# A change to a kernel

A Trainium2 kernel in raw Bass. Each change is traced through the code before it is run; then its result is given, and at the end why.

## The inputs

From the reference program:

~~~python
D_MODEL = 1024
BATCH = 1
SEQ = 1024
DEPTH = 1
PLE_DIM = 256
MIX_WIDTH = D_MODEL
POOL_WIDTH = MIX_WIDTH // 2
POOL_WINDOWS = (2, 4, 8, 16)
N_POOL_GROUPS = len(POOL_WINDOWS)
POOL_GROUP = POOL_WIDTH // N_POOL_GROUPS
HEAD_DIM = 64
ATTN_WIDTH = MIX_WIDTH - POOL_WIDTH
N_Q_HEADS = ATTN_WIDTH // HEAD_DIM
N_KV_HEADS = 2
GQA_GROUP = N_Q_HEADS // N_KV_HEADS
KV_WIDTH = N_KV_HEADS * HEAD_DIM
IN_WIDTH = POOL_WIDTH + ATTN_WIDTH + 2 * KV_WIDTH
WINDOW = 128
BLOCK = 128
D_FF = 4 * D_MODEL
LN_EPS = 1e-5
DEEPNORM_ALPHA = (2 * DEPTH) ** 0.25
DEEPNORM_BETA = (8 * DEPTH) ** -0.25
NEG_INF = -1e30
CHUNK = 64
N_PREV_CHUNKS = 8
BAND = (N_PREV_CHUNKS + 1) * CHUNK
H_A = 8
H_B = 8
W_A = H_A * HEAD_DIM
W_B = H_B * HEAD_DIM
W_MIX = W_A + W_B
W_IN = 3 * W_MIX
REL_CLIP = 128
SB_BLOCK = 128
D_FF_2 = 2816
CONV_WIDTH = 3
N_MOD = 6
EPS = 1e-6
_drawn_inputs = setup_inputs
def setup_inputs(seed=0):
    out = dict(first_inputs(seed))
    for name, value in second_inputs(seed + 1).items():
        if name != "x":
            out[name + "_2"] = value
    return out
def setup_inputs(seed=0):
    import zlib
    import numpy as np
    out = dict(_drawn_inputs(seed))
    spreads = {}
    factors = {'attn_sinks': 8.0, 'ln1_b': 2.676, 'b_ple_gate': 8.0, 'conv_b_2': 5.569}
    for name, (base, spread) in spreads.items():
        noise = np.random.default_rng([zlib.crc32(name.encode()), seed]).standard_normal(out[name].shape)
        drawn = base * np.exp(spread * noise) if base else spread * noise
        out[name] = __import__('jax').numpy.asarray(drawn.astype(out[name].dtype))
    for name, factor in factors.items():
        out[name] = (out[name] * factor).astype(out[name].dtype)
    return out
~~~

## The kernel

This version passes the check below. Parts that the changes do not touch are left out, as marked.

~~~python
import concourse.bass as bass
from concourse import mybir
from contextlib import ExitStack
F32 = mybir.dt.float32
F32R = mybir.dt.float32r
I32 = mybir.dt.int32
ALU = mybir.AluOpType
ACT = mybir.ActivationFunctionType
ds = bass.ds
P = 128
D = 1024
S = 1024
KT = D // P
RT = S // P
HB = 512
# ... lines 16 to 22 left out
WA = 5
# ... lines 24 to 42 left out
        rows, at = [], list(loads)
# ... lines 44 to 50 left out
        per = [at[0] - loads[0], at[1] - loads[1]]
# ... lines 52 to 58 left out
SEG = stream_table()
class Chain:
    def __init__(self, eng, sem):
        self.eng, self.sem, self.base, self.n, self.at = eng, sem, 0, 0, None
    def enter(self, i, per, first=0):
        self.base += self.n - first * per
        self.at, self.per, self.n = i, per, 0
    def leave(self, times):
        assert self.n == self.per, (self.n, self.per)
        self.base, self.at, self.n = self.base + times * self.per, None, 0
    def link(self, ins):
        ins.then_inc(self.sem, 1)
        self.n += 1
        if self.at is None:
            self.eng.wait_ge(self.sem, self.base + self.n)
        else:
            self.eng.wait_ge(self.sem, self.at * self.per + (self.base + self.n))
def build(nc, x, p, w_in, w_pool, pool_scale, attn_sinks, w_out, ln1_g, ln1_b, w_ff1, w_ff2,
# ... lines 77 to 83 left out
    with ctx:
        ctx.enter_context(nc.allow_non_contiguous_dma("per-feature vectors go to partitions"))
        def sem(name):
            return ctx.enter_context(nc.semaphore(name))
# ... lines 88 to 94 left out
        KB = 1024
        R_T = region(64 * KB)
        R_A = region(32 * KB)
        R_H = region(32 * KB)
        R_M = region(32 * KB)
        R_S = region(20 * KB)
        R_W = region(10 * KB)
        R_B = region(26 * KB + 64)
# ... lines 103 to 114 left out
        rows2 = place("rows2", [P, RT, D], F32, R_H)
# ... lines 116 to 125 left out
        att1.append(dict(att1[0], q=(place("q_hi1b", [P, S], F32R, R_H + 24 * KB),
                                     place("q_lo1b", [P, S], F32R, R_H + 28 * KB))))
        att2 = [qkv_set("2a", R_M, R_M + 8 * KB), qkv_set("2b", R_A, R_A + 8 * KB)]
# ... lines 129 to 160 left out
        sums = place("sums", [P, 2, S], F32, R_B + 8 * KB)
# ... lines 162 to 167 left out
        NA = WA * P
        prob2 = place("prob2", [P, 2, NA], F32, R_B)
# ... lines 170 to 216 left out
        rinv = small("rinv", [P, 16])
# ... lines 218 to 225 left out
        pd = ctx.enter_context(nc.psum_tensor("pd", [P, 2, 2 * HB], F32))
        pt = ctx.enter_context(nc.psum_tensor("pt", [P, 4, HB], F32))
# ... lines 228 to 232 left out
        split_hi = sem("split_hi")
        w_ready = sem("w_ready")
        tile_done = sem("tile_done")
        m_rows = sem("m_rows")
        t_free = sem("t_free")
        x_used = sem("x_used")
        m_free = sem("m_free")
        tp_done = sem("tp_done")
# ... lines 241 to 246 stand in the diff
        jb_lo = sem("jb_lo")
        loads = sem("loads")
        mid_out = sem("mid_out")
        mid_in = sem("mid_in")
        x_in = [sem("x_in0"), sem("x_in1")]
        x_back = [sem(f"x_back{r}") for r in range(RT)]
        base_consts = sem("base_consts")
        consts = sem("consts")
# ... lines 255 to 263 left out
        s_done = sem("s_done")
        nm_ready = sem("nm_ready")
# ... lines 266 to 269 left out
        pv_done = sem("pv_done")
# ... lines 271 to 283 left out
        o_done = sem("o_done")
# ... lines 285 to 344 left out
        TILE = {n: SEG[n]["tile"] for n in SEG}
# ... lines 346 to 353 left out
            n_ += k
        BSTEPS = [(hh, qt, c) for qt in range(8) for c in range(1 + (qt > 3)) for hh in range(2)]
        NB = len(BSTEPS)
        NS = 4 * NB
        def stick_step(z):
            hh, qt, c = BSTEPS[z % NB]
            nt = qt - 3 if c else min(qt + 1, 4)
            return z // NB, hh, qt, c, nt, 0 if c else qt + 1 - nt
# ... lines 362 to 367 stand in the diff
        JOBS2 = [("V", 0), ("V", 1), ("Q", 0), ("Q", 1), ("K", 0), ("K", 1), ("T", 0), ("T", 1)]
        NJ1, NJ2, NL2 = len(JOBS1), len(JOBS2), 6
        def job_plan(jobs, before, steps, total):
            work = [(e, kind, half, k) for e, (kind, half) in enumerate(jobs) if kind != "T" for k in range(KT)]
            parts = [[] for _ in range(total)]
            rest = work[before:]
            for g, w in enumerate(rest):
                parts[g * steps // len(rest)].append(w)
            for e, (kind, half) in enumerate(jobs):
# ... lines 377 to 385 stand in the diff
        def step1(g):
# ... lines 387 to 394 stand in the diff
            seg = SEG[name]
            u, slot, load, t = seg["rows"][c]
            def val(per, base):
                return base if i is None else i * per + base
            if u == "M":
                j = sum(r_[0] == "M" for r_ in seg["rows"][:c])
                hi, lo = mv_hi[:, j % 4, :], mv_lo[:, j % 4, :]
                free = (m_rows, val(8, 8 * CH[name])) if j == 0 else None
# ... lines 403 to 405 left out
            else:
                T = TILE[name] + t
                nk = 10 if name == "gate" else 8
                hi = st_hi[:, T % 2, 0:nk, :].rearrange("p k n -> p (k n)")
                lo = st_lo[:, T % 2, 0:nk, :].rearrange("p k n -> p (k n)")
                free = (tile_done, val(seg["tiles"], T - 1))
# ... lines 412 to 428 left out
        def _(sp):
# ... lines 430 to 487 left out
            def ff_units(name, i, i0):
                m, t = 0, 0 if name == "ffa" else 3
                for c, (u, slot, _, _) in enumerate(SEG[name]["rows"]):
                    room(name, None if isinstance(i, int) else i, c)
                    sp.sem_inc(loads, 1)
# ... lines 493 to 515 left out
            def in2_load(name, base, i, c):
                _, slot, _, _ = SEG[name]["rows"][c]
# ... lines 518 to 520 left out
            for i in range(SEG["in2a"]["n"]):
                for c in range(SEG["in2a"]["units"]):
                    if (i, c) == (0, 3):
                        sp.wait_ge(back_cp, KT)
# ... lines 525 to 536 left out
            def up_load(name, i, c, base, t, m):
                _, slot, _, _ = SEG[name]["rows"][c]
                room(name, i, c)
                sp.sem_inc(loads, 1)
# ... lines 541 to 566 left out
        def _(pool):
            def split(name, i, c):
# ... lines 569 to 575 left out
                if u == "M":
                    m = sum(r_[0] == "M" for r_ in seg["rows"][:c])
                    j, ch = m % 4, CH[name] + m // 4
                    if name == "out" and m == 0:
                        pool.wait_ge(s_done, 48)
                    if name == "out" and m >= 4:
                        if m == 4:
                            pool.wait_ge(pv_done, 64)
# ... lines 584 to 588 left out
                else:
                    T = TILE[name] + t
                    if name == "in2a" and (i, c) == (0, 2):
                        pool.wait_ge(tile_done, TILE["in2a"])
                        pool.wait_ge(ple_done, KT)
                    elif name in ("in2a", "in2b"):
                        w = T - TILE["in2a"] - 2
                        pool.wait_ge(jb_done, val(2 * NJ2, 4 * NJ1 + NJ2 * (w // 3) + 2 * (w % 3) + 2))
                    elif name == "in" and T >= 8:
                        pool.wait_ge(jb_done, NJ1 * (T - 7))
                    elif i is not None or T >= 2:
                        pool.wait_ge(tile_done, val(seg["tiles"], T - 1))
# ... lines 601 to 605 left out
                pool.tensor_tensor(hi.rearrange("p (k n) -> p k n", n=P), src.rearrange("p (k n) -> p k n", n=P),
                                   ones[:, :].unsqueeze(1).to_broadcast([P, nk, P]), ALU.mult).then_inc(split_hi, 1)
# ... lines 608 to 627 left out
            pool.sem_inc(base_consts, 1)
# ... lines 629 to 652 left out
        def _(pe):
            pe.wait_ge(base_consts, 1)
            def passes(out_ap, a_hi, a_lo, b_hi, b_lo, start, stop, check=False):
                pe.matmul(out_ap, a_hi, b_hi, start=start, stop=False, skip_group_check=check)
                pe.matmul(out_ap, a_hi, b_lo, start=False, stop=False, skip_group_check=check)
                return pe.matmul(out_ap, a_lo, b_hi, start=False, stop=stop, skip_group_check=check)
# ... lines 659 to 746 left out
            for half in range(2):
                for k in range(KT):
# ... lines 749 to 756 left out
                    last = passes(pd[:, 0, half * HB:(half + 1) * HB], st_hi[:, 0, k, :], st_lo[:, 0, k, :],
                                  actT_hi[:, k, half * HB:(half + 1) * HB],
                                  actT_lo[:, k, half * HB:(half + 1) * HB], k == 0, k == KT - 1, True)
            last.then_inc(tile_done, 1)
            def pool_mix(g):
# ... lines 762 to 765 left out
                for half in range(2):
                    last = passes(pt[:, half, :], pwr_hi[:, g, :], pwr_lo[:, g, :],
# ... lines 768 to 776 left out
            def product(bank, slot, half, k):
                return passes(pd[:, 0, bank * HB:(bank + 1) * HB], st_hi[:, slot, k, :], st_lo[:, slot, k, :],
                              actT_hi[:, k, half * HB:(half + 1) * HB], actT_lo[:, k, half * HB:(half + 1) * HB],
                              k == 0, k == KT - 1)
            def jobs1(j, part):
                for e, _, half, k in part:
                    if k == 0:
                        if half == 0:
                            pe.wait_ge(w_ready, 7 + j)
                        if j:
                            pe.wait_ge(jb_lo, NJ1 * j + e - 1)
                    last = product(half, j % 2, half, k)
                    if k == KT - 1:
                        last.then_inc(jb_done, 1)
            def jobs2(i, q, part):
                for e, kind, half, k in part:
# ... lines 793 to 810 stand in the diff
                if t:
                    tile(0, 0, t, 0, t)
                if t == 5:
                    pool_mix(3)
                elif 1 <= t <= 3:
                    pool_mix(t - 1)
            v_rows(5)
            pe.wait_ge(t_free, 6)
            for part in PLAN1[1]:
                jobs1(0, part)
            def nothing(s=0):
                pass
            def scores1(g):
                j, hh, qt, n = step1(g)
                (q_hi, q_lo), (k_hi, k_lo) = att1[j % 2]["q"], att1[j % 2]["k"]
                if g >= 2:
                    pe.wait_ge(nm_ready, g - 1)
                if hh == qt == 0:
                    pe.wait_ge(jb_lo, NJ1 * j + 2)
                b, k0 = slice(64 * hh, 64 * hh + 64), (qt + 1 - n) * P
                passes(pd[:, 1, g % 2 * HB:g % 2 * HB + n * P], q_hi[b, qt * P:(qt + 1) * P],
                       q_lo[b, qt * P:(qt + 1) * P], k_hi[b, k0:k0 + n * P],
                       k_lo[b, k0:k0 + n * P], True, True, True).then_inc(s_done, 1)
# ... lines 834 to 848 left out
            def outputs1(g):
                j, hh, qt, _ = step1(g)
# ... lines 851 to 855 left out
                if qt in (1, 4) and f:
                    pe.wait_ge(o_evac, 2 * f - (qt == 1))
# ... lines 858 to 879 left out
            pe.sem_inc(tile_done, 4)
            pe.sem_inc(o_done, 4)
            pe.sem_inc(o_head, 4)
            pe.sem_inc(pv_done, 64)
# ... lines 884 to 981 left out
            def back_tile(c):
                pe.wait_ge(xt_ready, c + 1 + (c == KT - 1))
# ... lines 984 to 1009 left out
            for c in range(KT - 1):
# ... lines 1011 to 1026 left out
            for half in range(2):
                if half:
                    pe.wait_ge(t_free, TILE["in2a"])
                for k in range(KT):
                    pe.wait_ge(mod_lo, 8 * half + k + 1)
                    alone("V", half, k)
                    alone("Q", half, k)
                    if (half, k) == (0, 1):
                        spread_rows(1)
            pe.wait_ge(w_ready, UN["in2a"] + 3)
            for half in range(2):
                pe.wait_ge(jb_hi, 4 * NJ1 + (3 if half else 1))
                for k in range(KT):
                    alone("K", half, k)
            for half in range(2):
                pe.wait_ge(jb_lo, 4 * NJ1 + 3 + half)
                for r in range(4):
# ... lines 1044 to 1062 stand in the diff
                    pe.wait_ge(pt_lo_s, N1 + z)
                for j in range(step2(z)[3]):
                    last = pe.transpose(ptT[:, j * P:(j + 1) * P], prob2[:, z % 2, j * P:(j + 1) * P], ident[:, :])
                last.then_inc(pt_done, 1)
            def outputs2(z):
                pair, hh, qt, n = step2(z)
# ... lines 1069 to 1079 stand in the diff
                              v[:, kt, :, hh, :], start=j == 0, stop=False, skip_group_check=True)
                    last = pe.matmul(o[:, 0:64], pT2_lo[:, z % 2, j * P:(j + 1) * P], v[:, kt, 0, hh, :],
# ... lines 1082 to 1096 stand in the diff
                if z0:
                    pe.wait_ge(b_stick, z0)
                if z0 % NB == 0:
                    pe.wait_ge(jb_lo, 4 * NJ1 + NL2 * (4 + pair) + 4)
                k0 = kt0 * P
                o = [pd[:, 1, hh * HB:hh * HB + nt * P] for hh in range(2)]
                for n, (q, k) in enumerate(((q_hi, k_hi), (q_hi, k_lo), (q_lo, k_hi))):
                    for hh in range(2):
                        b = slice(64 * hh, 64 * hh + 64)
                        last = pe.matmul(o[hh], q[b, qt * P:(qt + 1) * P], k[b, k0:k0 + nt * P], start=n == 0,
                                         stop=n == 2 and c == 1, skip_group_check=True)
                        if n == 2 and c == 1:
                            last.then_inc(b_s, 1)
                if c == 0:
                    for hh in range(2):
                        pe.matmul(o[hh][:, (nt - 1) * P:nt * P], ident_r[:, :], drop_r[:, :], start=False, stop=True,
                                  skip_group_check=True).then_inc(b_s, 1)
# ... lines 1114 to 1122 left out
            def outputs3(z):
                pair, hh, qt, c, nt, kt0 = stick_step(z)
                v = att2[pair % 2]["v"]
                if z % NB == 0:
                    pe.wait_ge(jb_lo, 4 * NJ1 + NL2 * (5 + pair))
                    if pair == 0:
                        pe.wait_ge(o_done, 8)
                if qt % 4 == c == 0 and half_of(z) >= 2:
# ... lines 1131 to 1163 left out
            def beside3(s):
                if s == 72:
                    pe.wait_ge(jb_lo, 4 * NJ1 + NL2 * 8)
# ... lines 1167 to 1199 left out
            pe.sem_inc(m_rows, 8)
            pe.sem_inc(tile_done, 24)
# ... lines 1202 to 1248 left out
        def _(act):
# ... lines 1250 to 1272 left out
            def to_actT(nk, k0=0):
                def f(b):
                    half, kt = b // nk, b % nk
                    return actT_hi[:, k0 + kt, half * HB:(half + 1) * HB]
                return f
            def tile_out(i, per, t, buf, func=ACT.Copy, **kw):
# ... lines 1279 to 1281 left out
                act.activation(buf[:, t % 2, :], pd[:, t % 2, :], func, **kw).then_inc(t_free, 1)
# ... lines 1283 to 1290 left out
                                   scale=pscale[:, t - 1:t]).then_inc(pool_out, 1)
            tile_out(0, 0, 5, evac_att)
            def stick_weight_hi(ends, q):
                for e, kind, half in ends:
                    u = next_unit(q, e) if kind != "T" and half else None
                    if u is not None:
                        hi, _, src, landed, _ = stick_unit(u)
                        act.wait_ge(*landed)
# ... lines 1299 to 1308 stand in the diff
                    elif kind == "T":
                        act.activation(kv["v"][:, 4 * half:4 * half + 4, 0, :, :],
                                       src.rearrange("p (r h c) -> p r h c", h=2, c=64), ACT.Copy).then_inc(jb_hi, 1)
                    elif kind == "Q":
                        act.activation(kv["q"][0][:, cols], src, ACT.Copy, scale=QSCALE).then_inc(jb_hi, 1)
                    else:
                        act.activation(kv["k"][0][:, cols], src, ACT.Copy).then_inc(jb_hi, 1)
            def value_hi(j):
                act.wait_ge(o_evac, 4 * j + 4)
                act.activation(actT_hi[:, 4 + j, :], o1T[:, j, :], ACT.Copy).then_inc(oc_hi, 1)
            def beside1(j, s):
                if j < 3:
                    job_hi(0, NJ1 * (j + 1), att1[(j + 1) % 2], ended(PLAN1[1][s]), None)
                elif s < 8 and s % 2 == 0:
                    if s == 0:
                        act.wait_ge(jb_done, 4 * NJ1)
                    act.activation(actT_hi[:, s // 2, :], ypool[:, s // 2, :], ACT.Copy).then_inc(yp_hi, 1)
                elif s in (8, 10, 12):
                    value_hi((s - 8) // 2)
            def exps1(g):
                n, s = step1(g)[3] * P, g % 16
                act.wait_ge(nm_ready, g + 1)
# ... lines 1331 to 1334 left out
            def parts1(g):
                qt, n = step1(g)[2:]
                f = g // 8
                act.wait_ge(pt_done, g + 1)
                if f:
                    act.wait_ge(ov_done, 7 * (f - 1) + min(qt + 1, 7))
                c0 = (2 * qt + 1 - n) * P
                act.activation(pT1_hi[:, c0:c0 + n * P], pt[:, 2 + g % 2, 0:n * P], ACT.Copy)\
# ... lines 1343 to 1361 left out
            act.sem_inc(t_free, 4)
# ... lines 1363 to 1365 left out
            act.dma_start(ext.ap()[:, 0:511].unsqueeze(2), bass.AP(rel_rev.tensor, 0, [[257, 8], [0, 511], [1, 1]])).then_inc(ext_in, 16)
# ... lines 1367 to 1381 left out
            def norm_rows(name, base, cols):
                for r in range(RT):
                    std_of(base + r)
                    act.wait_ge(shift_rdy, base + r + 1)
                    act.activation(acc[:, r, :], acc[:, r, :], ACT.Identity, bias=nmx[:, r:r + 1],
                                   scale=rinv[:, r:r + 1]).then_inc(row_done, 1)
# ... lines 1388 to 1390 left out
            def weight_hi(name, i, c):
                hi, _, src, free, landed, _ = unit_of(name, i, c)
# ... lines 1393 to 1471 left out
            def last_sig(half):
# ... lines 1473 to 1478 left out
                act.activation(gate_s[:, 1, c], pd[:, 1, c], ACT.Sigmoid, bias=b_gate[:, 7:8]).then_inc(sig_half, 1)
# ... lines 1480 to 1485 left out
            def last_root(half):
                act.wait_ge(sq_rows, half + 1)
                act.activation(rms[:, 4 * half:4 * half + 4], pd[:, 0, half * HB:half * HB + 4], ACT.Sqrt,
                               bias=eps[:, 1:2], scale=1.0 / D).then_inc(rms_rows, 1)
            def mod_cols_of(n):
                half, k = n // KT, n % KT
# ... lines 1492 to 1501 left out
            act.sem_inc(t_free, 1)
# ... lines 1503 to 1506 left out
            for pair in range(2):
                act.dma_start(bias2[pair][:, :, :], bass.AP(rel_rows, 2 * pair * (P * 768) + P - 1,
                                                            [[767, P], [P * 768, 2], [1, NA]])).then_inc(bias_in[pair % 2], 16)
            back_copy(6)
            for n in range(2 * KT):
                mod_cols_of(n)
                if n == 1:
                    back_copy(7)
            act.wait_ge(mid_out, 16 * RT)
            job_hi(0, 4 * NJ1, att2[0], [(e, kind, half) for e, (kind, half) in enumerate(ALONE)], "alone", 1)
            def bias_load(pair):
# ... lines 1518 to 1524 stand in the diff
            def parts2(z):
                n = step2(z)[3] * P
                act.wait_ge(pt_done, N1 + z + 1)
# ... lines 1528 to 1544 stand in the diff
                act.wait_ge(b_s, z + 1)
                if z >= 2:
                    act.wait_ge(b_w, z - 1)
                act.activation(keep[:, z % 2, 0:n], x, ACT.Sigmoid, scale=-1.0).then_inc(b_keep, 1)
                if z >= 3:
                    act.wait_ge(b_t, z - 2)
                act.activation(stick[:, z % 3, 0:n], x, ACT.Sigmoid).then_inc(b_stick, 1)
            def turned_hi(z):
# ... lines 1553 to 1557 left out
            def rows3_of(g):
                head, hf = g // 4 * 2 + g % 2, g // 2 % 2
                return (rows2[:, 4 * hf:4 * hf + 4, HB + 64 * head:HB + 64 * head + 64],
                        pt[:, g % 2, :].rearrange("p (r c) -> p r c", c=P))
            def mixed_hi(b, bank):
                job, half, kt = TPJ["o2"] + b, b // 4 % 2, b // 8 * 4 + b % 4
                act.wait_ge(tp_done, job + 1)
                act.activation(actT_hi[:, kt, half * HB:(half + 1) * HB], bank, ACT.Copy).then_inc(tp_hi, 1)
            def mix_weight_hi(c):
                hi, _, src, free, landed, _ = unit_of("out2", None, c)
# ... lines 1568 to 1571 left out
            def beside3(s):
                if 2 <= s < 10:
                    if s > 2:
                        act.wait_ge(oa_sq, s - 2)
                    act.activation(oa_junk[:, :], rows2[:, s - 2, 0:HB], ACT.Square,
                                   accum_out=ssq[:, s - 2:s - 1]).then_inc(oa_sq, 1)
                if s == 73:
                    act.wait_ge(bc_mm, 1)
                    act.wait_ge(oa_sq, 8)
                    act.activation(mix_gate[:, :], pd[:, 0, :], ACT.Copy).then_inc(gb_rows, 1)
# ... lines 1582 to 1590 left out
            act.wait_ge(o_done, 8)
# ... lines 1592 to 1606 left out
            act.sem_inc(t_free, 24)
# ... lines 1608 to 1686 left out
        def _(dve):
# ... lines 1688 to 1703 left out
            def T(t_, nk, k0=0):
                return lambda b: t_[:, k0 + b % nk, (b // nk) * HB:(b // nk + 1) * HB]
            tp_lo_plain("x", range(16), T(actT_hi, 8), T(actT_lo, 8))
# ... lines 1707 to 1709 left out
            dve.tensor_tensor(c_act[:, :], c_act[:, :], c_col[:, :], ALU.mult).then_inc(ada_used, 2)
            for g in range(4):
# ... lines 1712 to 1721 left out
                link(dve.tensor_tensor(src[:, 0:w], src[:, 0:w], wcount[:, 0:w], ALU.mult))
                link(dve.tensor_tensor(src[:, 0:w], src[:, 0:w], u[:, 0:w], ALU.subtract))
                link(dve.scalar_tensor_tensor(out=src[:, w:S], in0=src[:, w:S], scalar=1.0 / w, in1=u[:, w:S],
                                              op0=ALU.mult, op1=ALU.subtract))
                dve.sem_inc(x_used, 1)
# ... lines 1727 to 1730 left out
            split(att1[0]["k"][0][:, :], att1[0]["k"][1][:, :], evac_att[:, 0, :], x_used)
            dve.wait_ge(v_done, 1)
            split(att1[0]["v"][:, :, 0, :, :], att1[0]["v"][:, :, 1, :, :],
                  ptT.rearrange("p (r h c) -> p r h c", h=2, c=64), x_used)
            def stick_weight_lo(ends, q):
                for e, kind, half in ends:
                    u = next_unit(q, e) if kind != "T" and half else None
                    if u is not None:
# ... lines 1739 to 1750 stand in the diff
                        dve.scalar_tensor_tensor(out=lo[:, cols], in0=src, scalar=QSCALE, in1=hi[:, cols].bitcast(F32),
                                                 op0=ALU.mult, op1=ALU.subtract).then_inc(jb_lo, 1)
                    elif kind == "K":
                        hi, lo = kv["k"]
                        dve.tensor_tensor(lo[:, cols], src, hi[:, cols].bitcast(F32), ALU.subtract).then_inc(jb_lo, 1)
                    else:
                        v = kv["v"][:, 4 * half:4 * half + 4, :, :, :]
                        dve.tensor_tensor(v[:, :, 1, :, :], src.rearrange("p (r h c) -> p r h c", h=2, c=64),
                                          v[:, :, 0, :, :].bitcast(F32), ALU.subtract).then_inc(jb_lo, 1)
# ... lines 1760 to 1763 left out
            def beside1(j, s):
                if j < 3:
                    job_lo(0, NJ1 * (j + 1), att1[(j + 1) % 2], ended(PLAN1[1][s]), None)
                elif s < 8 and s % 2 == 0:
# ... lines 1768 to 1771 left out
                elif s in (8, 10, 12):
                    value_lo((s - 8) // 2)
            def top1(g):
                j, hh, qt, n = step1(g)
                s = g % 16
                dve.wait_ge(s_done, g + 1)
# ... lines 1778 to 1780 left out
                link(dve.tensor_tensor_reduce(out=logit1[:, g % 3, 0:n * P],
                                              in0=pd[:, 1, g % 2 * HB:g % 2 * HB + n * P],
# ... lines 1783 to 1785 left out
                dve.tensor_scalar(nmx[:, s:s + 1], mx[:, s:s + 1], sink[:, j + 4 * hh:j + 4 * hh + 1], -1.0,
                                  ALU.max, ALU.mult).then_inc(nm_ready, 1)
            def scale1(g):
# ... lines 1789 to 1791 left out
                dve.tensor_scalar(prob1[:, g % RING, 0:n], prob1[:, g % RING, 0:n], rinv[:, s:s + 1], None,
                                  ALU.mult).then_inc(scaled, 1)
            def low1(g):
                qt, n = step1(g)[2:]
                dve.wait_ge(pt_hi_s, g + 1)
                c0 = (2 * qt + 1 - n) * P
                dve.tensor_tensor(pT1_lo[:, c0:c0 + n * P], pt[:, 2 + g % 2, 0:n * P],
                                  pT1_hi[:, c0:c0 + n * P].bitcast(F32), ALU.subtract).then_inc(pt_lo_s, 1)
# ... lines 1800 to 1812 left out
            dve.sem_inc(x_used, 4)
# ... lines 1814 to 1819 left out
            def shift(r, n):
                dve.wait_ge(std_done, n)
                link(dve.reciprocal(rinv[:, r:r + 1], std[:, r % 2:r % 2 + 1]))
                dve.scalar_tensor_tensor(out=nmx[:, r:r + 1], in0=mv2[:, r % 2, 0:1], scalar=-1.0,
                                         in1=rinv[:, r:r + 1], op0=ALU.mult, op1=ALU.mult).then_inc(shift_rdy, 1)
# ... lines 1825 to 1868 left out
            def weight_lo(name, i, c):
                hi, lo, src, _, _, n = unit_of(name, i, c)
                dve.wait_ge(split_hi, n)
                dve.tensor_tensor(lo, src, hi.bitcast(F32), ALU.subtract).then_inc(w_ready, 1)
            def ada_step(i, k):
# ... lines 1874 to 1882 left out
                if k == 7:
                    dve.wait_ge(ada_used, i * 8 + 10)
                    dve.sem_inc(ada_full, 1)
# ... lines 1886 to 1971 left out
            def row_diag(half):
                c = slice(4 * half, 4 * half + 4)
                dve.wait_ge(rms_rows, half + 1)
                link(dve.reciprocal(rinv[:, c], rms[:, c]))
                dve.tensor_tensor(rdiag[:, c, :], ident[:, :].unsqueeze(1).to_broadcast([P, 4, P]),
                                  rinv[:, c].unsqueeze(2).to_broadcast([P, 4, P]), ALU.mult).then_inc(rdiag_rdy, 1)
            def scale_cols(n):
                half, k = n // KT, n % KT
                dve.wait_ge(r_cast, half + 1)
                dve.tensor_tensor(scaled_T[:, n % 4, :], xT[:, k, half * HB:(half + 1) * HB], pt[:, half, :],
                                  ALU.mult).then_inc(xs_rdy, 1)
            def mod_rest(n):
                half, k = n // KT, n % KT
                c = slice(half * HB, (half + 1) * HB)
# ... lines 1986 to 1996 left out
            for n in range(1, 2 * KT + 1):
                if n < 2 * KT:
                    scale_cols(n)
                mod_rest(n - 1)
            dve.sem_inc(x_used, 8)
            job_lo(0, 4 * NJ1, att2[0], [(e, kind, half) for e, (kind, half) in enumerate(ALONE)], "alone", 1)
            def mask_bias(pair):
                dve.wait_ge(bias_in[pair % 2], 16 * (pair // 2 + 1))
                dve.memset(bias2[pair % 2][0:64, :, 576:640], -BIG)
# ... lines 2006 to 2017 stand in the diff
                dve.tensor_scalar(nmx[:, s:s + 1], mx[:, s:s + 1], -1.0, None, ALU.mult).then_inc(nm_ready, 1)
            def low2(z):
                n = step2(z)[3] * P
                dve.wait_ge(pt_hi_s, N1 + z + 1)
# ... lines 2022 to 2053 stand in the diff
                head, hf = g // 4 * 2 + g % 2, g // 2 % 2
                return (rows2[:, 4 * hf:4 * hf + 4, HB + 64 * head:HB + 64 * head + 64],
                        pt[:, g % 2, :].rearrange("p (r c) -> p r c", c=P))
            def tails(z):
                pair, hh, qt, c, nt, kt0 = stick_step(z)
                f, n, c1 = hh, nt * P, S - (qt + 1 - kt0 - nt) * P
                kept = keep[:, z % 2, 0:n][:, ::-1]
                dve.wait_ge(b_keep, z + 1)
                link(dve.tensor_tensor_scan(tail[:, f % 2, c1 - n:c1][:, ::-1], kept, kept,
                                            tail[:, f % 2, c1:c1 + 1], ALU.mult, ALU.min))
                w = stick[:, z % 3, 0:n]
                dve.wait_ge(b_stick, z + 1)
                dve.tensor_tensor(w, w, tail[:, f % 2, c1 - n + 1:c1 + 1], ALU.mult).then_inc(b_w, 1)
# ... lines 2067 to 2071 left out
            def inverse_roots(out_, sums_, width):
                n = out_.shape[1]
                v, t = rsq_v[:, 0:n], rsq_t[:, 0:n]
                link(dve.tensor_scalar(v, sums_, 1.0 / width, RMS_EPS, ALU.mult, ALU.add))
                link(dve.tensor_scalar(out_.bitcast(I32), v.bitcast(I32), -0.5, 1597463007.0, ALU.mult, ALU.add))
                for _ in range(3):
                    link(dve.tensor_tensor(t, out_, out_, ALU.mult))
                    link(dve.tensor_tensor(t, t, v, ALU.mult))
                    link(dve.tensor_scalar(t, t, -0.5, 1.5, ALU.mult, ALU.add))
                    link(dve.tensor_tensor(out_, out_, t, ALU.mult))
            def mixed_lo(b, bank):
                job, half, kt = TPJ["o2"] + b, b // 4 % 2, b // 8 * 4 + b % 4
                c = slice(half * HB, (half + 1) * HB)
                dve.wait_ge(tp_hi, job + 1)
                dve.tensor_tensor(actT_lo[:, kt, c], bank, actT_hi[:, kt, c].bitcast(F32), ALU.subtract)\
                    .then_inc(tp_lo, 1)
            def mix_weight_lo(c):
                hi, lo, src, _, _, n = unit_of("out2", None, c)
                dve.wait_ge(split_hi, n)
                dve.scalar_tensor_tensor(out=lo, in0=src, scalar=gab[:, c:c + 1], in1=hi.bitcast(F32),
                                         op0=ALU.mult, op1=ALU.subtract).then_inc(w_ready, 1)
            def first_half_sum(n):
# ... lines 2094 to 2098 left out
                dve.scalar_tensor_tensor(out=half_gated[:, h, :], in0=pd[:, 0, c], scalar=rsq_a[:, r:r + 1],
                                         in1=mix_gate[:, c], op0=ALU.mult, op1=ALU.mult).then_inc(c0_free, 1)
# ... lines 2101 to 2141 left out
            dve.sem_inc(x_used, 24)
            dve.sem_inc(m_free, 8)
# ... lines 2144 to 2148 left out
            def second_sum(r):
# ... lines 2150 to 2154 left out
                dve.scalar_tensor_tensor(out=gated1[:, :], in0=pdr(r), scalar=rsq_b[:, r:r + 1], in1=mix_gate[:, :],
                                         op0=ALU.mult, op1=ALU.mult).then_inc(m_free, 1)
# ... lines 2157 to 2191 left out
            def up_tiles(i, name, nh, first, f0, last=False):
                at = 0 if i is None else i
                per = 0 if i is None else 8
                for j in range(nh):
                    dve.wait_ge(x_used, at * per + (first + 2 * j))
                    for v in range(2):
# ... lines 2198 to 2207 left out
                        if v == 0:
                            ins.then_inc(cv_done, 1)
                            dve.wait_ge(cv_done, at * 4 + (f0 + j + 1))
                            dve.sem_inc(x_used, 1)
# ... lines 2212 to 2237 left out
            def final_row(r):
# ... lines 2239 to 2242 left out
                dve.scalar_tensor_tensor(out=evac[:, r % 2, :], in0=acc[:, r, :], scalar=rinv[:, r:r + 1],
                                         in1=row_g[:, :], op0=ALU.mult, op1=ALU.mult).then_inc(fin_rdy, 1)
            for r in range(RT):
                gated_row(r, row_b, gated2, 8 * CH["upb"] + r, lambda: dve.wait_ge(m_rows, 8 * CH["upb"] + r + 1))
                dve.wait_ge(m_free, 8 * CH["upb"] + r + 1)
                dve.sem_inc(row_done, 1)
# ... lines 2249 to 2256 left out
def kernel(**inputs):
# ... lines 2258 to 2263 left out
    for name in _INS:
# ... lines 2265 to 2269 left out
        args.append(nc.dram_tensor(f"in_{name}", a.shape, _mybir.dt.from_np(a.dtype), kind="ExternalInput").ap())
    args.append(nc.dram_tensor("out_0", (1, S, D), F32, kind="ExternalOutput").ap())
# ... lines 2272 to 2274 left out
~~~

## The check

Each version is built for the chip and then run in the instruction-level simulator with its race detector on. The run must end, and the outputs must be finite and agree with the reference within bounds. A version can fail by a data race, a semaphore race, a deadlock, NaN or inf, wrong values, a read of memory that it has not written, or a refusal by the build. The simulator fills memory that was never written with NaN and refuses most reads of bytes that still belong to an earlier tile. The race detector takes semaphore waits and drains, with what follows from them, as order. Queue order serves between TensorE's matmuls and transposes, except in the row-tile case below; on another engine it does not order a compute instruction's write after an earlier compute instruction's read, whatever the distance. It also counts as data races, when nothing orders them, two engines on one PSUM bank and 32-partition quadrant, reads included; two matmuls from different row tiles of one tiling mode into one bank and quadrant; and two Pool instructions in which different Q7 cores both read or both write the same 16 partitions, the cores being counted from each operand's start partition. A wait on an engine's compute instruction covers its earlier compute instructions. Most reads of SBUF or PSUM bytes last written under another tensor's name are refused, padding included.

## Change 1, to the kernel above

~~~diff
--- before.py
+++ after.py
@@ -241,6 +241,8 @@
         tp_hi = sem("tp_hi")
         tp_lo = sem("tp_lo")
         o_head = sem("o_head")
+        o_half = sem("o_half")
+        s_small = sem("s_small")
         o_rows = sem("o_rows")
         jb_done = sem("jb_done")
         jb_hi = sem("jb_hi")
@@ -362,6 +364,8 @@
         def half_of(z):
             pair, hh, qt = stick_step(z)[:3]
             return pair * 4 + qt // 4 * 2 + hh
+        def half2_ended(z):
+            return z // 16 * 4 + z % 16 // 8 * 2 + z % 2 if 0 <= z < N2 and z % 8 >= 6 else None
         def half_ended(z):
             return half_of(z) if 0 <= z < NS and stick_step(z)[2:4] in ((3, 0), (7, 1)) else None
         JOBS1 = [("Q", 0), ("Q", 1)]
@@ -377,9 +381,18 @@
                 if kind == "T":
                     parts[total - 2 + half].append((e, kind, half, KT - 1))
             return work[:before], parts
+        def pair_plan():
+            parts = [[] for _ in range(16)]
+            for e, (kind, half) in enumerate(JOBS2):
+                if kind == "T":
+                    parts[14 + half].append((e, kind, half, KT - 1))
+                else:
+                    for k in range(KT):
+                        parts[1 + 2 * e + k // 4].append((e, kind, half, k))
+            return parts
         PLAN1 = job_plan(JOBS1, 0, 11, 16)
         N1 = 64
-        PLAN_A = job_plan(JOBS2, 0, 14, 16)
+        PLAN_A = pair_plan()
         N2 = 64
         PLAN_B = job_plan(JOBS2, 0, 21, NB)
         ALONE = [("V", 0), ("Q", 0), ("V", 1), ("Q", 1), ("K", 0), ("K", 1), ("T", 0), ("T", 1)]
@@ -387,8 +400,14 @@
             j, s = g // 16, g % 16
             return j, s // 8, s % 8, min(s % 8, 1) + 1
         def step2(z):
-            qt = z % 8
-            return z // 16, z // 8 % 2, qt, min(qt, WA - 1) + 1
+            qt = z % 16 // 2
+            return z // 16, z % 2, qt, min(qt, WA - 1) + 1
+        def col2(z):
+            return 8 * (z % 2) + z % 16 // 2
+        def logits2(hh, n):
+            if n > 4:
+                return pd[:, :, :].rearrange("p a b -> p (a b)")[:, HB + hh * 896:HB + hh * 896 + n * P]
+            return pd[:, 1, hh * HB:hh * HB + n * P]
         def ended(part):
             return [(e, kind, half) for e, kind, half, k in part if k == KT - 1]
         def unit_of(name, i, c):
@@ -793,18 +812,26 @@
                     if k == 0 or kind == "T":
                         if kind != "T" and half == 0:
                             pe.wait_ge(w_ready, i * 6 + (UN["in2a"] + 3 * q + e // 2 + 1))
-                        if e in (2, 3):
+                        if q < 5:
+                            if e in (1, 2):
+                                pe.wait_ge(jb_hi, i * (2 * NJ2) + (4 * NJ1 + NJ2 * q + e))
+                            else:
+                                pe.wait_ge(jb_lo, i * (2 * NL2) + (4 * NJ1 + NL2 * q + max(e - 2, 0)))
+                        elif (q, e) == (5, 0):
+                            pe.wait_ge(jb_lo, i * (2 * NL2) + (4 * NJ1 + NL2 * q))
+                        elif e in (2, 3):
                             pe.wait_ge(jb_hi, i * (2 * NJ2) + (4 * NJ1 + NJ2 * q + e - 1))
                         elif e < 2:
                             pe.wait_ge(jb_lo, i * (2 * NL2) + (4 * NJ1 + NL2 * q + e - 1))
                         else:
                             pe.wait_ge(jb_lo, i * (2 * NL2) + (4 * NJ1 + NL2 * q + e - 3))
+                    bank = half if q >= 5 else 0
                     if kind == "T":
                         for r in range(4):
-                            last = pe.transpose(pd[:, 0, half * HB + r * P:half * HB + (r + 1) * P],
+                            last = pe.transpose(pd[:, 0, bank * HB + r * P:bank * HB + (r + 1) * P],
                                                 v_cols[:, (4 * half + r) * P:(4 * half + r + 1) * P], ident[:, :])
                     else:
-                        last = product(half, (3 * q + e // 2 + 1) % 2, half, k)
+                        last = product(bank, (3 * q + e // 2 + 1) % 2, half, k)
                     if k == KT - 1:
                         last.then_inc(jb_done, 1)
             for t in range(6):
@@ -1044,19 +1071,41 @@
                     last = pe.transpose(pd[:, 0, half * HB + r * P:half * HB + (r + 1) * P],
                                         v_cols[:, (4 * half + r) * P:(4 * half + r + 1) * P], ident[:, :])
                 last.then_inc(jb_done, 1)
-            def scores2(z):
-                pair, hh, qt, n = step2(z)
+            def scores2(z0):
+                pair, _, qt, n = step2(z0)
                 (q_hi, q_lo), (k_hi, k_lo) = att2[pair % 2]["q"], att2[pair % 2]["k"]
-                if z:
-                    pe.wait_ge(nm_ready, N1 + z)
-                if z % 16 == 0:
+                if z0:
+                    pe.wait_ge(nm_ready, N1 + z0)
+                if z0 % 16 == 0:
                     pe.wait_ge(jb_lo, 4 * NJ1 + NL2 * pair + 4)
-                b, k0 = slice(64 * hh, 64 * hh + 64), (qt - n + 1) * P
-                for c0 in range(0, n * P, HB):
-                    c1 = min(c0 + HB, n * P)
-                    last = passes(pd[:, 1, c0:c1], q_hi[b, qt * P:(qt + 1) * P], q_lo[b, qt * P:(qt + 1) * P],
-                                  k_hi[b, k0 + c0:k0 + c1], k_lo[b, k0 + c0:k0 + c1], True, True)
-                last.then_inc(s_done, 1)
+                terms = ((q_hi, k_hi), (q_hi, k_lo), (q_lo, k_hi))
+                def term(hh, m, c0, c1):
+                    b, k0 = slice(64 * hh, 64 * hh + 64), (qt - n + 1) * P
+                    q, k = terms[m]
+                    return pe.matmul(logits2(hh, n)[:, c0:c1], q[b, qt * P:(qt + 1) * P], k[b, k0 + c0:k0 + c1],
+                                     start=m == 0, stop=m == 2, skip_group_check=True)
+                if n <= 4:
+                    for m in range(3):
+                        for hh in range(2):
+                            last = term(hh, m, 0, n * P)
+                            if m == 2:
+                                last.then_inc(s_done, 1)
+                else:
+                    a_small, a_main = (HB, HB + P), (0, HB)
+                    b_small, b_main = (0, P), (P, P + HB)
+                    term(0, 0, *a_small)
+                    term(1, 0, *b_main)
+                    term(0, 1, *a_small)
+                    term(0, 2, *a_small).then_inc(s_small, 1)
+                    term(1, 1, *b_main)
+                    term(0, 0, *a_main)
+                    term(1, 2, *b_main)
+                    term(0, 1, *a_main)
+                    pe.wait_ge(s_small, 4 * pair + qt - 3)
+                    term(1, 0, *b_small)
+                    term(0, 2, *a_main).then_inc(s_done, 1)
+                    term(1, 1, *b_small)
+                    term(1, 2, *b_small).then_inc(s_done, 1)
             def turn2(z):
                 pe.wait_ge(p_ready, N1 + z + 1)
                 if z:
@@ -1069,11 +1118,13 @@
                 v = att2[pair % 2]["v"]
                 if z % 16 == 0:
                     pe.wait_ge(jb_lo, 4 * NJ1 + NL2 * pair + 6)
-                    pe.wait_ge(o_done, 4 + pair)
-                if z % 16 == 8:
-                    pe.wait_ge(o_head, 4 + pair + 1)
+                    if pair == 0:
+                        pe.wait_ge(o_done, 4)
+                g = pair * 4 + qt // 4 * 2 + hh
+                if qt % 4 == 0 and g >= 2:
+                    pe.wait_ge(o_half, g - 1)
                 pe.wait_ge(pt_lo_s, N1 + z + 1)
-                o = pt[:, qt // 4, (qt % 4) * P:(qt % 4 + 1) * P]
+                o = pt[:, hh, (qt % 4) * P:(qt % 4 + 1) * P]
                 for j in range(n):
                     kt = qt - n + 1 + j
                     pe.matmul(o.rearrange("p (a b) -> p a b", b=64), pT2_hi[:, z % 2, j * P:(j + 1) * P],
@@ -1082,15 +1133,15 @@
                                      start=False, stop=j == n - 1, skip_group_check=True)
                 last.then_inc(pv_done, 1)
             scores2(0)
-            for z in range(N2 + 1):
+            for z in range(N2 + 2):
+                if z % 2 and z + 1 < N2:
+                    scores2(z + 1)
+                if 1 <= z < N2 + 1:
+                    turn2(z - 1)
                 if z < N2:
-                    jobs2(0, 1 + z // 16, PLAN_A[1][z % 16])
-                if z + 1 < N2:
-                    scores2(z + 1)
-                if z < N2:
-                    turn2(z)
-                if z:
-                    outputs2(z - 1)
+                    jobs2(0, 1 + z // 16, PLAN_A[z % 16])
+                if z >= 2:
+                    outputs2(z - 2)
             def scores3(z0):
                 pair, _, qt, c, nt, kt0 = stick_step(z0)
                 (q_hi, q_lo), (k_hi, k_lo) = att2[pair % 2]["q"], att2[pair % 2]["k"]
@@ -1299,10 +1350,11 @@
                         if u == 17:
                             act.wait_ge(w_ready, UN["in2a"] + 17)
                         act.activation(hi, src, ACT.Copy).then_inc(split_hi, 1)
-            def job_hi(i, n, kv, ends, q, q_slot=0):
+            def job_hi(i, n, kv, ends, q, q_slot=0, one=False):
                 for e, kind, half in ends:
                     act.wait_ge(jb_done, i * (2 * NJ2) + (n + e + 1))
-                    src = pd[:, q_slot if kind == "Q" else 0, half * HB:(half + 1) * HB]
+                    bank = 0 if one else half
+                    src = pd[:, q_slot if kind == "Q" else 0, bank * HB:(bank + 1) * HB]
                     cols = slice(half * HB, (half + 1) * HB)
                     if kind == "V":
                         act.activation(v_cols[:, cols], src, ACT.Copy).then_inc(jb_hi, 1)
@@ -1518,7 +1570,7 @@
                 act.dma_start(bias2[pair % 2][:, :, :], bass.AP(rel_rows, 2 * pair * (P * 768) + P - 1,
                                                                 [[767, P], [P * 768, 2], [1, NA]])).then_inc(bias_in[pair % 2], 16)
             def exps2(z):
-                s, n = z % 16, step2(z)[3] * P
+                s, n = col2(z), step2(z)[3] * P
                 act.wait_ge(nm_ready, N1 + z + 1)
                 act.activation(prob2[:, z % 2, 0:n], prob2[:, z % 2, 0:n], ACT.Exp, bias=nmx[:, s:s + 1],
                                accum_out=den[:, s:s + 1]).then_inc(p_ready, 1)
@@ -1528,17 +1580,17 @@
                 if z >= 2:
                     act.wait_ge(pv_done, N1 + z - 1)
                 act.activation(pT2_hi[:, z % 2, 0:n], ptT[:, 0:n], ACT.Copy).then_inc(pt_hi_s, 1)
-            for z in range(N2 + 1):
-                if z:
-                    parts2(z - 1)
+            for z in range(N2 + 2):
+                if 2 <= z < N2 + 2:
+                    parts2(z - 2)
+                if 1 <= z <= N2:
+                    q, part = 1 + (z - 1) // 16, ended(PLAN_A[(z - 1) % 16])
+                    job_hi(0, 4 * NJ1 + NJ2 * q, att2[q % 2], part, q, one=True)
+                    stick_weight_hi(part, q)
                 if z < N2:
                     exps2(z)
                     if z % 16 == 1 and 16 < z < 48:
                         bias_load(z // 16 + 1)
-                if z:
-                    q, part = 1 + (z - 1) // 16, ended(PLAN_A[1][(z - 1) % 16])
-                    job_hi(0, 4 * NJ1 + NJ2 * q, att2[q % 2], part, q)
-                    stick_weight_hi(part, q)
             def signs(z):
                 n = stick_step(z)[4] * P
                 x = pd[:, 1, z % 2 * HB:z % 2 * HB + n]
@@ -1739,12 +1791,13 @@
                         hi, lo, src, _, n = stick_unit(u)
                         dve.wait_ge(split_hi, n)
                         dve.tensor_tensor(lo, src, hi.bitcast(F32), ALU.subtract).then_inc(w_ready, 1)
-            def job_lo(i, n, kv, ends, q, q_slot=0):
+            def job_lo(i, n, kv, ends, q, q_slot=0, one=False):
                 for e, kind, half in ends:
                     if kind == "V":
                         continue
                     dve.wait_ge(jb_hi, i * (2 * NJ2) + (n + e + 1))
-                    src = pd[:, q_slot if kind == "Q" else 0, half * HB:(half + 1) * HB]
+                    bank = 0 if one else half
+                    src = pd[:, q_slot if kind == "Q" else 0, bank * HB:(bank + 1) * HB]
                     cols = slice(half * HB, (half + 1) * HB)
                     if kind == "Q":
                         hi, lo = kv["q"]
@@ -2006,12 +2059,13 @@
                 link(dve.memset(bias2[pair % 2][64:128, :, 0:64], -BIG))
             def top2(z):
                 pair, hh, _, n = step2(z)
-                s, n = z % 16, n * P
-                dve.wait_ge(s_done, N1 + z + 1)
+                x = logits2(hh, n)
+                s, n = col2(z), n * P
+                dve.wait_ge(s_done, N1 + (z // 2 + 1) * 2)
                 if z >= 2:
                     dve.wait_ge(pt_done, N1 + z - 1)
                 dve.memset(nmx[:, s:s + 1], 0.0)
-                link(dve.tensor_tensor_reduce(out=prob2[:, z % 2, 0:n], in0=pd[:, 1, 0:n],
+                link(dve.tensor_tensor_reduce(out=prob2[:, z % 2, 0:n], in0=x,
                                               in1=bias2[pair % 2][:, hh, NA - n:NA], scale=1.0,
                                               scalar=-3e38, op0=ALU.add, op1=ALU.max,
                                               accum_out=mx[:, s:s + 1]))
@@ -2022,32 +2076,35 @@
                 dve.tensor_tensor(pT2_lo[:, z % 2, 0:n], ptT[:, 0:n], pT2_hi[:, z % 2, 0:n].bitcast(F32),
                                   ALU.subtract).then_inc(pt_lo_s, 1)
             def head_out(g):
-                dve.wait_ge(pv_done, N1 + 8 * g + 8)
-                c = slice(8 * (g % 2), 8 * (g % 2) + 8)
-                o_out = rows2[:, :, 64 * g:64 * g + 64]
+                pair, half, hh = g // 4, g // 2 % 2, g % 2
+                dve.wait_ge(pv_done, N1 + 16 * pair + 8 * half + 6 + hh + 1)
+                c = slice(8 * hh + 4 * half, 8 * hh + 4 * half + 4)
+                head = 2 * pair + hh
+                o_out = rows2[:, 4 * half:4 * half + 4, 64 * head:64 * head + 64]
                 link(dve.reciprocal(rinv[:, c], den[:, c]))
-                o = pt[:, 0:2, :].rearrange("p a (b n) -> p (a b) n", n=P)
+                o = pt[:, hh, :].rearrange("p (b n) -> p b n", n=P)
                 link(dve.tensor_copy(o_out, o[:, :, 0:64]))
                 link(dve.tensor_tensor(o_out, o_out, o[:, :, 64:P], ALU.add))
-                if g < 7:
-                    dve.sem_inc(o_done if g % 2 else o_head, 1)
-                last = dve.tensor_tensor(o_out, o_out, rinv[:, c].unsqueeze(2).to_broadcast([P, 8, 64]), ALU.mult)
-                if g == 7:
+                dve.sem_inc(o_half, 1)
+                last = dve.tensor_tensor(o_out, o_out, rinv[:, c].unsqueeze(2).to_broadcast([P, 4, 64]), ALU.mult)
+                if g % 4 == 3:
                     last.then_inc(o_done, 1)
                 else:
                     link(last)
             mask_bias(0)
             mask_bias(1)
-            for z in range(N2 + 2):
+            for z in range(N2 + 4):
                 if z < N2:
                     top2(z)
+                if 2 <= z < N2 + 2:
+                    low2(z - 2)
                 if 1 <= z <= N2:
-                    low2(z - 1)
-                    q, part = 1 + (z - 1) // 16, ended(PLAN_A[1][(z - 1) % 16])
-                    job_lo(0, 4 * NJ1 + NJ2 * q, att2[q % 2], part, q)
+                    q, part = 1 + (z - 1) // 16, ended(PLAN_A[(z - 1) % 16])
+                    job_lo(0, 4 * NJ1 + NJ2 * q, att2[q % 2], part, q, one=True)
                     stick_weight_lo(part, q)
-                if z >= 9 and (z - 9) % 8 == 0:
-                    head_out((z - 9) // 8)
+                g = half2_ended(z - 3)
+                if g is not None:
+                    head_out(g)
                 if z in (28, 44):
                     mask_bias(z // 16 + 1)
             def rows3_of(g):
~~~

### Trace

1. Hunks in order.
- New semaphores `o_half`, `s_small`.
- `half2_ended(z)`: index g of a finished (pair, half, head) group.
- `pair_plan()` replaces `job_plan` for `PLAN_A`.
- `step2` interleaves heads (hh = z%2, qt = z%16//2); `col2`; `logits2` places scores in `pd`.
- `jobs2`: new waits for q<5; all those jobs go to bank 0 of `pd`.
- `scores2`: both heads at once, row tiles 0 and 64; `s_small`.
- `outputs2`: output bank `pt[:, hh]`, wait on `o_half`; `o_head` wait removed.
- PE loop reordered.
- `job_hi`/`job_lo` gain `one`; `exps2` uses `col2`; ACT loop reordered.
- `top2` reads `logits2`; `head_out` works per half, and `o_done` moves; DVE loop reordered.

2. Bank layout. `pd` is [P,2,1024], flat banks 0..3. For n≤4, head hh writes bank 2+hh, at most 512 columns. For n=5, head 0 covers flat 512..1152 and head 1 covers 1408..2048. So a_main is bank 1, a_small is bank 2 (1024..1152), b_small is bank 2 (1408..1536), b_main is bank 3. No matmul crosses a bank.

3. Do the two row tiles collide in bank 2? `term(0, 2, *a_small).then_inc(s_small, 1)` precedes `pe.wait_ge(s_small, 4 * pair + qt - 3)`. n=5 holds for qt 4..7. Pair 0 qt 4 waits 1, pair 3 qt 7 waits 16, and both equal the count. The Trainium skill ("PSUM — Partial Sum Buffer") states that a first matmul clears the bits of the whole bank but not the data; a_small is complete by then, so it survives. From one call to the next, head 0 re-enters bank 2 after head 1's b_small; `nm_ready ≥ N1+z0` follows top2(z0−1), which waited `s_done ≥ N1+z0`, the increment on the last b_small. Closed by that chain.

4. DVE against PE and ACT in these banks. `top2` waits `N1 + (z // 2 + 1) * 2`: z=0,1 wait 66, z=63 waits 128, so both heads are complete before either read. `scores2(z0)` waits for both reads. Bank 1 is first used at `scores2(8)`; the "alone" evacuations of bank 1 are covered by `jb_lo ≥ 8+6` in `outputs2(0)`, issued at PE iteration 2. Jobs with q 1..4 remain in bank 0.

5. Job waits on bank 0. Per q there are 8 `jb_hi` and 6 `jb_lo` increments (Q0,Q1,K0,K1,T0,T1). e=0 waits lo base, the previous T1. e=1,2 wait hi base+e, the V copies. e=3 waits lo+1 (Q0), e=7 waits lo+5 (T0). Each is the last reader of the previous job. For (5,0), lo base 8+30 is q=4's T1. For (5,1), `e - 1` gives base+0, also met. Bank 1 for (5,1) was last read by top2(62), before job_lo T1 in DVE iteration 64, which increments that count.

6. Plan. Jobs V0..K1 occupy steps 1+2e, 2+2e, so K1 ends at step 12; T0 at 14, T1 at 15. Every part index is in range.

7. Deadlock? PE iteration 15: `scores2(16)` needs `nm_ready` 80 (top2(15)) and `jb_lo` 8+6+4 (K1, DVE iteration 13). top2(15) needs `pt_done` N1+14, turn2(13), from PE iteration 14. DVE iteration z does top2(z), low2(z−2), job_lo(z−1), head_out. low2(z−2) needs parts2(z−2) (ACT z), which needs turn2(z−2) (PE z−1) and outputs2(z−4) (PE z−2). turn2(z−1) at PE z needs exps2(z−1) (ACT z−1) and low2(z−2) (DVE z); DVE z's top2 needs scores issued at the start of PE z−1 or earlier. exps2(z) follows job_hi(z−1), whose job ends in PE z−1. `outputs2(16)` at PE 18 needs T1's lo from DVE 16. Every wait points backwards.

8. `o_half`. z=8 (g=2) waits 1; head_out(0) runs at DVE iteration 9 (z−3=6), waiting `pv_done` N1+7, outputs2(6) at PE 8. outputs2(8) is PE 10. z=63's group 15 starts at z=57 and waits 14, head_out(13). The increment follows the linked reads of `pt`. head_out(g) reads bank hh while PE writes the other bank. Bank reuse is ordered.

9. `prob2`, `ptT`, `pT2`. top2(z) waits turn2(z−2), which followed exps2(z−2). turn2(z) waits low2(z−1). parts2(z) waits outputs2(z−2), and low2(z) follows through `pt_hi_s`. All unchanged in form and still sufficient.

10. `den` columns. Column s is rewritten 16 steps later. head_out(0) reads columns 0..3 at DVE 9, linked; exps2(16) follows top2(16). The tightest case is head_out(3), columns 12..15, DVE 18; the rewrite of column 12 is exps2(25), after top2(25). `nmx[:, s]` memset by top2(z+16) follows `pt_done` for z+14, hence exps2(z+14) and earlier ACT work. Ordered.

11. K/Q/V buffer reuse. Jobs of q=pair+1 write `att2[q % 2]`, last read by pair−1. Its last outputs2 is z=16·pair−1, issued at PE iteration 16·pair+1. The Q copy follows `jb_done` of Q0 (step 6), and the T copy that writes v follows step 14; both are later PE instructions, and a wait covers earlier ones. Safe.

12. Bias. `bias_load(2)` at ACT z=17 follows exps2's wait `nm_ready ≥ N1+18`, so top2(15), the last reader of pair 0's bias, is done. z=33 likewise. `mask_bias(2)` at DVE 28 precedes top2(32).

13. `o_done` counts. PE adds 4 earlier; then g=3,7,11,15 give 5..8, the same total as before (g=1,3,5,7). Is any wait ambiguous? `pe.wait_ge(o_done, 4)` is met by PE's own increment, and the 5th comes later through `pv_done`. Waits for 8 need all four. Increments at g=3,7,11 sit on an engine instruction nobody waits on singly, which needs no wait. `o_head` now stays at 4; any other wait on it lies in lines left out.

14. The unlinked `last` at g=3,7,11 reads `rinv[:, 12:16]` and writes `rows2`. Before the change only g==7 was unlinked. The next write of `rinv[:, 12:16]` is the reciprocal in head_out(7). Between them DVE runs many `link` waits on later DVE instructions, for example in top2(19), and a wait on an engine's compute instruction covers its earlier compute instructions. So the write-after-read is ordered. g=15 is the final one, as g=7 was before. `rows2` readers wait `o_done ≥ 8` or sit in lines left out.

15. Chain counts are formed dynamically in static loops; `link` calls change in number, with `at` None giving `base + n`. DVE loop to z=67: half2_ended(62),(63) give g=14,15 at z=65,66. PE runs outputs2(63) at z=65, turn2(63) at z=64; ACT runs parts2(63) at z=65. All 64 are issued.

16. Boundary into phase 3. `scores3(0)` writes banks 2,3 after `jb_lo` for q=4's K1 only, but follows outputs2(63), which waited `pt_lo_s` N1+64, low2(63), after top2(63). `outputs3(0)` waits `o_done ≥ 8` before touching `pt`.

17. Values. `col2` = 8hh+qt matches `c = 8*hh + 4*half`. half2_ended(6)=0, (7)=1, (14)=2, (15)=3 match (half, hh). Output slots qt%4 map to rows 4·half+qt%4, head 2·pair+hh. Each slot's `start=j == 0` clears bits only after the earlier slot in that bank is complete.

18. No fault was found on the printed lines. The riskiest new access is the sharing of bank 2 by two row tiles, closed by `pe.wait_ge(s_small, 4 * pair + qt - 3)` within a call and by the `nm_ready` wait between calls. Remaining doubt lies in left-out lines, chiefly weight staging under the new job timing and other `o_head` waits. The forecast is a pass.

Verdict before the run: it passes the check (chance of passing: 80 in 100).

### Result

The version passed the check. It also gave the right result on a Trainium2 chip.

## Why change 1 passed

A near version failed with a data race:

~~~text
PsumBankConflict: PSUM bank conflict (core 0): PE WRITE(pd) and the earlier PE WRITE(pd) both use PSUM bank 2, partitions 0-31, and nothing orders them: the earlier instruction is PE instruction #5594 and engine PE is only synchronized with PE instructions through #5572. PSUM collision: two Tensor Engine matmuls from different row tiles (stationary operands at SBUF partitions 0 and 64, tiling mode 64x128) write the same PSUM bank quadrant (partitions 0-127 and 0-127) without ordering. The PE array runs different row tiles of one tiling mode concurrently; on trn2 this is NRT error 1004 (PSUM_COLLISION) at 4 or more fp32 columns per matmul and silently wrong sums at 1-2 columns.
[cut]
~~~

From that version to this one:

~~~diff
--- before.py
+++ after.py
@@ -243,4 +243,5 @@
         o_head = sem("o_head")
         o_half = sem("o_half")
+        s_small = sem("s_small")
         o_rows = sem("o_rows")
         jb_done = sem("jb_done")
@@ -1096,9 +1097,10 @@
                     term(1, 0, *b_main)
                     term(0, 1, *a_small)
-                    term(0, 2, *a_small)
+                    term(0, 2, *a_small).then_inc(s_small, 1)
                     term(1, 1, *b_main)
                     term(0, 0, *a_main)
                     term(1, 2, *b_main)
                     term(0, 1, *a_main)
+                    pe.wait_ge(s_small, 4 * pair + qt - 3)
                     term(1, 0, *b_small)
                     term(0, 2, *a_main).then_inc(s_done, 1)
~~~

The change scores both heads in one `scores2` call, from partitions 0 and 64, which are different row tiles. For n ≤ 4 each head has its own bank of `pd` (2 + hh). For n = 5, `logits2` gives head 0 flat columns 512..1152 and head 1 columns 1408..2048, so a_small (1024..1152) and b_small (1408..1536) share bank 2.

The Trainium skill ("PSUM — Partial Sum Buffer") states that different row tiles may not access one bank at once and that software must order them; disjoint columns do not help.

The order comes from `term(0, 2, *a_small).then_inc(s_small, 1)` and `pe.wait_ge(s_small, 4 * pair + qt - 3)` ahead of `term(1, 0, *b_small)`. The value is 1 at pair 0, qt 4, and 16 at pair 3, qt 7, the count of increments so far. Between calls, `pe.wait_ge(nm_ready, N1 + z0)` follows `top2(z0 - 1)`, which waited for the last b_small's `s_done`.

The near version lacks that increment and wait. Its message names two PE writes to `pd` in bank 2, stationary operands at partitions 0 and 64, with nothing ordering them: likely an a_small matmul (#5594) and the first b_small matmul. Message and skill page agree. That version on a chip: not run. The passing version was also right on the chip.

The trace in hindsight. Step 3 decided it, on step 2's bank map: the `s_small` wait closes bank 2, values 1 and 16 recount. Step 7's "T1's lo from DVE 16" for `outputs2(16)` holds on recount: it waits `jb_lo` ≥ 8+6+6 = 20, and T1 of q=1 is step 15, evacuated at DVE iteration 16 as part `(z - 1) % 16` = 15. Step 5's "top2(62)" for bank 1 also holds, head 0 alone using it. Step 10 is wrong only in singling out `head_out(3)` as the tightest case: the four groups of a pair tie at a gap of 7 iterations (9 to 16, 10 to 17, 17 to 24, 18 to 25), and the order it gives holds. Steps 13, 14 and 18 rested on left-out lines (`o_head` waits, `rows2` readers, weight staging); the pass settles those for the check.

To carry over. When a change interleaves matmuls whose operands start at different partitions (row tiles 0 and 64), map each output range to its PSUM bank. Where two row tiles of one tiling mode share a bank and quadrant, even in disjoint columns, look for what orders them, such as an increment on the earlier tile's last matmul and a TensorE wait, or an explicit drain, before the other tile's first, within a call and between calls.
